# A change to a kernel

A Trainium2 kernel in Tile for eight cores. Each change is traced through the code before it is run; then its result is given, and at the end why.

## The inputs

From the reference program:

~~~python
D_MODEL = 2048
BATCH = 1
SEQ = 256
DEPTH = 1
D_MIX = D_MODEL
A_WIDTH = D_MIX // 2
A_HEADS = 8
A_HEAD_DIM = A_WIDTH // A_HEADS
IDX_HEADS = 16
IDX_DIM = 64
TOPK_MAX = 256
Q_BLOCK = 64
B_WIDTH = D_MIX - A_WIDTH
B_HEADS = 4
B_KEY_WIDTH = B_WIDTH // 2
B_DK = B_KEY_WIDTH // B_HEADS
B_DV = B_WIDTH // B_HEADS
GATE_RANK = 16
GATE_TEMP = 16.0
CHUNK = 64
NUM_BUCKETS = 32
MAX_DISTANCE = 128
EPS = 1e-6
IN_WIDTHS = (A_WIDTH, A_WIDTH, A_WIDTH, A_WIDTH,
             IDX_HEADS * IDX_DIM, IDX_DIM, IDX_HEADS,
             B_KEY_WIDTH, B_KEY_WIDTH, B_WIDTH, B_WIDTH,
             GATE_RANK)
IN_COLS = sum(IN_WIDTHS)
kernel_name = "hymba_dsa_gla_adaln_trunk"
_drawn_inputs = setup_float32
def setup_float32(seed: int = 0) -> dict:
    key = jax.random.key(0)
    ks = jax.random.split(key, 12)
    f32 = jnp.float32
    nrm = lambda k, shape, s: jax.random.normal(k, shape, f32) * s
    return {
        "x": nrm(ks[0], (BATCH, SEQ, D_MODEL), 1.0),
        "c": nrm(ks[1], (BATCH, D_MODEL), 1.0),
        "w_ada": nrm(ks[2], (DEPTH, D_MODEL, 3 * D_MODEL), 0.5 * D_MODEL ** -0.5),
        "b_ada": nrm(ks[3], (DEPTH, 3 * D_MODEL), 0.02),
        "norm_g": 1.0 + nrm(ks[4], (DEPTH, D_MODEL), 0.02),
        "w_in": nrm(ks[5], (DEPTH, D_MODEL, IN_COLS), D_MODEL ** -0.5),
        "w_alpha_up": nrm(ks[6], (DEPTH, GATE_RANK, B_KEY_WIDTH), GATE_RANK ** -0.5),
        "b_alpha": nrm(ks[7], (DEPTH, B_KEY_WIDTH), 0.02),
        "gla_g": 1.0 + nrm(ks[8], (DEPTH, B_DV), 0.02),
        "w_out": nrm(ks[9], (DEPTH, D_MIX, D_MODEL), D_MIX ** -0.5),
        "rel_bias": nrm(ks[10], (NUM_BUCKETS, A_HEADS), 0.5),
        "final_g": 1.0 + nrm(ks[11], (D_MODEL,), 0.02),
    }
def setup_float32(seed=0):
    import zlib
    import numpy as np
    out = dict(_drawn_inputs(seed))
    spreads = {}
    factors = {'b_ada': 3.811,
     'norm_g': 7.565,
     'b_alpha': 30.617,
     'gla_g': 33.376,
     'rel_bias': 3.618,
     'final_g': 8.644}
    for name, (base, spread) in spreads.items():
        noise = np.random.default_rng([zlib.crc32(name.encode()), seed]).standard_normal(out[name].shape)
        drawn = base * np.exp(spread * noise) if base else spread * noise
        out[name] = __import__('jax').numpy.asarray(drawn.astype(out[name].dtype))
    for name, factor in factors.items():
        out[name] = (out[name] * factor).astype(out[name].dtype)
    return out
def setup_inputs():
    return {k: jnp.asarray(v).astype(jnp.bfloat16) for k, v in setup_float32(0).items()}
~~~

## The kernel

This version passes the check below.

~~~python
import math
import numpy as np
from concourse import bass, mybir
from concourse import libnrt as L
BF = mybir.dt.bfloat16
F32 = mybir.dt.float32
SYNC = mybir.DependencyInfo(mybir.DependencyClass.Sync, mybir.DependencyReason.DATA)
ACT = mybir.ActivationFunctionType
OP = mybir.AluOpType
AX = mybir.AxisListType
GROUPS = [list(range(8))]
EIGHT = ("core_a", "core_b", "hbm")
NEG = -(2.0 ** 100)
TAKEN = -(2.0 ** 127)
CLAMP = 16.0 * 80.0
def input_shard_spec():
    return {
        "x": (None, None, EIGHT),
        "norm_g": (None, EIGHT),
        "w_alpha_up": (None, None, ("core_a", "core_b")),
        "b_alpha": (None, ("core_a", "core_b")),
        "gla_g": (None, "hbm"),
        "w_out": (None, None, EIGHT),
        "rel_bias": (None, EIGHT),
        "final_g": (EIGHT,),
    }
def bucket_bounds():
    d = np.arange(256)
    df = np.maximum(d, 1).astype(np.float32)
    large = 16 + (np.log(df / np.float32(16)) / np.float32(math.log(8.0)) * np.float32(16)).astype(np.int32)
    large = np.minimum(large, 31)
    return np.where(d < 16, d, large)
def onehot_table():
    b = bucket_bounds()
    t = np.zeros((33, 384), np.float32)
    for j in range(383):
        d = 255 - j
        if d >= 0:
            t[b[d], j] = 1.0
        else:
            t[32, j] = 1.0
    return t
def selection_table():
    t = np.zeros((128, 32), np.float32)
    for p in range(128):
        t[p, p % 32] = 1.0
    return t
def head_table():
    t = np.zeros((16, 16), np.float32)
    for c in range(4):
        for e in range(2):
            for g in range(2):
                t[4 * (2 * g + c // 2) + 2 * (c % 2) + e, 4 * c + 2 * g + e] = 1.0
    return t
def causal_table():
    t = np.where(np.arange(256)[None, :] <= np.arange(256)[:, None], 0.0, NEG).astype(np.float32)
    return t.reshape(2, 8, 16, 256).transpose(1, 0, 2, 3).reshape(256, 256).astype(mybir.dt.np(BF))
def decay_table():
    tri = np.zeros((128, 128), np.float32)
    for c in (0, 64):
        tri[c:c + 64, c:c + 64] = -np.triu(np.ones((64, 64)))
    mid, last = tri[:, [31, 95]], tri[:, [63, 127]]
    return np.concatenate([tri - np.repeat(mid, 64, axis=1), last - mid, last, mid], axis=1)
def packed_table():
    t = np.zeros((8, 128, 184), np.float32)
    t[:, :, 0:32] = selection_table()
    t[:, :, 32:166] = decay_table()
    t[:, 0:16, 166:182] = head_table()
    t[0::2, :, 182] = 128.0 ** -0.5
    t[1::2, :, 182] = 1.0
    for r in range(8):
        t[r, 2 * (r // 2):2 * (r // 2) + 2, 183] = 1.0 / 256.0
    return t.reshape(1024, 184)
def peer(arm, r):
    phys = L.logical_to_physical_core_id(arm.logical - arm.logical % 8 + r, arm.node_id_4)
    pa = L.PhysicalAddress.from_phys(phys, node_id=arm.node_id_4)
    return dict(pid=pa.pnc, routing_id=pa.rid, dma_engine_mask=L.get_dma_mask_from_physical(arm.pa.phys, phys))
def arrivals(arm, r):
    phys = L.logical_to_physical_core_id(arm.logical - arm.logical % 8 + r, arm.node_id_4)
    return L.get_dma_mask_from_physical(phys, arm.pa.phys).bit_count()
def kernel(tc, ins, outs):
    nc = tc.nc
    with (
        tc.sbuf_pool(name="sb", bufs=1) as sb,
        tc.tile_pool(name="ps", bufs=8, space=bass.MemoryType.PSUM) as ps,
        tc.tile_pool(name="dr", bufs=1, space=bass.MemoryType.DRAM) as dr,
    ):
        body(tc, nc, ins, outs[0], sb, ps, dr)
def body(tc, nc, ins, out, sb, ps, dr):
    pid = nc.sync.partition_id()
    pid_ve = nc.vector.partition_id()
    par = pid % 2
    pair = pid // 2
    PE, DVE, ACTE, POOL, SP = (nc.tensor, nc.vector, nc.scalar, nc.gpsimd, nc.sync)
    onehot_d = nc.inline_tensor(onehot_table().astype(mybir.dt.np(BF)), name="onehot_tab")
    pack_d = nc.inline_tensor(packed_table(), name="pack_tab")
    causal_d = nc.inline_tensor(causal_table(), name="causal_tab")
    def bank(name):
        return ps.tile([128, 512], F32, name=name, tag="b")
    def bank16(name):
        return ps.tile([128, 1024], BF, name=name, tag="b")
    def tile(name, shape, dt=F32):
        return sb.tile(shape, dt, name=name)
    modc = tile("modc", [128, 4])
    hown = tile("hown", [128, 2, 256], BF)
    hT = [tile(f"hT{b}", [128, 8, 256], BF) for b in range(2)]
    ssx = tile("ssx", [128, 2])
    ssxall = tile("ssxall", [128, 8, 2])
    zst = tile("zst", [128, 8, 2, 2, 16])
    zq8 = tile("zq8", [128, 8, 64])
    ikst = tile("ikst", [128, 32])
    bast = tile("bast", [32, 32], BF)
    ikall = tile("ikall", [128, 8, 2, 16])
    baall = tile("baall", [32, 8, 2, 16], BF)
    zbst = tile("zbst", [128, 2, 256], BF)
    zrx = tile("zrx", [128, 2, 256], BF)
    wsl = tile("wsl", [128, 2, 96], BF)
    sp = tile("sp", [96, 8, 32])
    spall = tile("spall", [96, 8, 32])
    qk = tile("qk", [128, 2, 256], BF)
    vst = tile("vst", [128, 2, 256], BF)
    vv = tile("vv", [128, 2, 2, 128], BF)
    xst = tile("xst", [128, 2, 256], BF)
    qk = tile("qk", [128, 2, 256], BF)
    gg = tile("gg", [128, 2, 256])
    msk = tile("msk", [32, 256], BF)
    mall = tile("mall", [128, 2, 256], BF)
    ssrow = tile("ssrow", [1, 256], BF)
    ssall = tile("ssall", [8, 256], BF)
    mixb = tile("mixb", [128, 256], BF)
    mixball = [tile(f"mixball{t}", [128, 8, 128], BF) for t in range(2)]
    mixa = tile("mixa", [128, 2, 128], BF)
    mixaall = [tile(f"mixaall{t}", [128, 8, 128], BF) for t in range(2)]
    zall = [tile(f"zall{t}", [128, 8, 256], BF) for t in range(2)]
    zssall = [tile(f"zssall{t}", [128, 8, 2]) for t in range(2)]
    shared = [t[:] for t in (ssxall, *hT, spall, zq8, ikall, baall, zrx, qk, vv, mall, ssall, *mixball, *mixaall, *zall, *zssall)]
    E = mybir.EngineType
    with (
        tc.manual_schedule(engines={E.PE, E.DVE, E.Activation, E.Pool, E.SP}),
        tc.collective(replica_groups=GROUPS, shared_outs=shared, sems=21) as cc,
    ):
        (S_XS, S_H0, S_H1, S_WS, S_Z, S_ZB, S_X, S_V, S_M, S_SS, S_MB0, S_MB1, S_MA0, S_MA1, S_O0, S_O1, S_Q0, S_Q1, S_IK, S_BA, LOC) = cc.sems
        sent = {r: 0 for r in range(8)}
        LINC = POOL.remote_dma_broadcast_local_sem_inc
        def bcast(dst, src, sem, **pat):
            for r in range(8):
                sent[r] += LINC
            return cc.remote_dma_broadcast_einops(dst, src, remote_sem=sem, local_sem=LOC, **pat)
        def exchange(sem, bufs, sends, wait=True):
            for arm in tc.SwitchCoreId([E.Pool], n=128):
                me = arm.logical % 8
                n = 0
                for r, dst, src in sends(me):
                    to = peer(arm, r)
                    cc.remote_dma(dst, src, remote_sem=sem, local_sem=LOC, **to)
                    n += to["dma_engine_mask"].bit_count()
                if arm.logical < 8:
                    sent[me] += n
                if wait:
                    arrived(arm, sem, bufs, sends)
        def arrived(arm, sem, bufs, sends):
            me = arm.logical % 8
            total = sum(arrivals(arm, s) for s in range(8) for r, _, _ in sends(s) if r == me)
            if total:
                cc.wait_inc(sem, total, acquire=bufs)
        def await_all(sem, bufs, sends):
            for arm in tc.SwitchCoreId([E.Pool], n=128):
                arrived(arm, sem, bufs, sends)
        flow = []
        def paced(inst, depth=5):
            if len(flow) >= depth:
                tc.add_manual_dep(inst.ins, flow[-depth], SYNC, reason="bounded number of loads in flight")
            flow.append(inst.ins.name)
        x_sb = tile("x_sb", [128, 2, 256], BF)
        crow = tile("crow", [16, 128], BF)
        brow = tile("brow", [1, 3, 256], BF)
        gcol = tile("gcol", [128, 2], BF)
        onehot = tile("onehot", [33, 384], BF)
        relb = tile("relb", [32, 1], BF)
        ACTE.dma_start(out=crow[:], in_=ins["c"][0].rearrange("(k p) -> k p", p=128))
        ACTE.dma_start(out=x_sb[:], in_=ins["x"][0].rearrange("(t p) d -> p t d", p=128))
        ACTE.preload_act_table_set("natural_log_exp_and_others")
        w_ada = ins["w_ada"][0].rearrange("(k p) c -> p k c", p=128)
        w_in = ins["w_in"][0].rearrange("(k p) c -> p k c", p=128)
        w_in_b = ins["w_in"][0].rearrange("(r b p) c -> p b r c", b=2, p=128)
        wss = tile("wss", [128, 16, 2, 256], BF)
        for kk in range(0, 16, 4):
            for j in range(2):
                paced(SP.dma_start(out=wss[:, kk:kk + 4, j, :],
                                   in_=w_ada[:, kk:kk + 4, bass.ds(pid * 256 + 2048 * j, 256)]), 5)
            if kk == 0:
                SP.dma_start(out=brow[:], in_=ins["b_ada"].rearrange("o (j c) -> o j c", j=3)[:, :, bass.ds(pid * 256, 256)])
            if kk == 4:
                SP.dma_start(out=gcol[:], in_=ins["norm_g"][0].rearrange("(k p) -> p k", p=128))
        SP.dma_start(out=wsl[:, :, 0:80], in_=w_in[:, bass.ds(pid * 2, 2), 5120:5200])
        SP.dma_start(out=wsl[:, :, 80:96], in_=w_in[:, bass.ds(pid * 2, 2), 8272:8288])
        ones = tile("ones", [128, 128], BF)
        DVE.memset(ones[:], 1.0)
        ones32 = tile("ones32", [128, 128])
        DVE.memset(ones32[:], 1.0)
        eps = tile("eps", [128, 1])
        DVE.memset(eps[:], 1e-6)
        qbias = tile("qbias", [128, 1])
        DVE.memset(qbias[:], -0.5 * math.log(128.0))
        ident = tile("ident", [128, 128], BF)
        POOL.affine_select(out=ident[:], in_=ones[:], pattern=[[-1, 128]], compare_op=OP.is_equal, fill=0.0,
                           base=0, channel_multiplier=1)
        relw = tile("relw", [33, 128], BF)
        POOL.memset(relw[:], NEG)
        walpha = tile("walpha", [33, 128], BF)
        POOL.memset(walpha[0:32], 0.0)
        ident32 = tile("ident32", [128, 128])
        DVE.tensor_copy(out=ident32[:], in_=ident[:])
        sq = tile("sq", [128, 2, 256], BF)
        for t in range(2):
            ACTE.activation(sq[:, t, :], x_sb[:, t, :], ACT.Square, accum_out=ssx[:, t:t + 1])
        cc.wait_inc(S_XS, bcast(ssxall[:], ssx[:], S_XS, repeat="R p f -> S p R f"), acquire=[ssxall[:]])
        for t in range(2):
            POOL.memset(zall[t][:], 0.0)
        wz, wx, wv, wy, wg, wo = (tile(n, [128, 16, 256], BF) for n in ("wz", "wx", "wv", "wy", "wg", "wo"))
        def load(dst, off, ks=(0, 4, 8, 12)):
            for k in ks:
                paced(SP.dma_start(out=dst[:, k:k + 4, :], in_=w_in_b[:, k // 8, k % 8:k % 8 + 4, bass.ds(off, 256)]))
        wz_off = pair * 256 + par * 1104 + 4096
        load(wz, wz_off, (0, 4, 8))
        csig = tile("csig", [16, 128])
        ACTE.activation(csig[:], crow[:], ACT.Exp, scale=-1.0)
        DVE.tensor_scalar(csig[:], csig[:], 1.0, None, OP.add)
        DVE.reciprocal(csig[:], csig[:])
        cact_r = tile("cact_r", [16, 128], BF)
        DVE.tensor_tensor(cact_r[:], csig[:], crow[:], OP.mult)
        pxt = bank16("pxt")
        for t in range(2):
            for b in range(2):
                PE.transpose(pxt[:, 256 * b + 128 * t:256 * b + 128 * (t + 1)], x_sb[:, t, 128 * b:128 * (b + 1)], ident[:])
        pcg = bank16("pcg")
        PE.transpose(pcg[:, 0:16], cact_r[:], ident[0:16, 0:16])
        cT = tile("cT", [128, 16], BF)
        DVE.tensor_copy(out=cT[:], in_=pcg[:, 0:16])
        pmod = bank("pmod")
        warm = bank("warm")
        def mod_cols(ks):
            for k in ks:
                for j in range(2):
                    for h in range(2):
                        c = 2 * j + h
                        PE.matmul(pmod[:, c:c + 1], lhsT=wss[:, k, j, 128 * h:128 * (h + 1)], rhs=cT[:, k:k + 1],
                                  start=(k == 0 and c == 0), stop=(k == 15 and c == 3))
                if k == 3:
                    for j in range(2):
                        for h in range(2):
                            PE.matmul(pmod[:, 2 * j + h:2 * j + h + 1], lhsT=brow[0:1, j, 128 * h:128 * (h + 1)],
                                      rhs=ones[0:1, 0:1], start=False, stop=False)
        def awake(n):
            for w in range(n):
                PE.matmul(warm[:], lhsT=wss[:, w, 0, 0:128], rhs=wss[:, w].rearrange("p a b -> p (a b)"), start=True, stop=True)
        mod_cols(range(0, 8))
        rsx = tile("rsx", [128, 2])
        rdg = tile("rdg", [128, 2, 128])
        rbc = tile("rbc", [128, 256])
        uT = tile("uT", [128, 2, 256])
        DVE.tensor_reduce(rsx[:], ssxall[:].rearrange("p r t -> p t r"), AX.X, OP.add)
        ACTE.activation(rsx[:], rsx[:], ACT.Ln, scale=1.0 / 2048, bias=eps[:, 0:1])
        ACTE.activation(rsx[:], rsx[:], ACT.Exp, scale=-0.5)
        for t in range(2):
            DVE.tensor_scalar(rdg[:, t, :], ident32[:], rsx[:, t:t + 1], None, OP.mult)
        prb = bank("prb")
        PE.matmul(prb[:, 0:256], lhsT=ones32[:], rhs=rdg[:].rearrange("p a b -> p (a b)"), start=True, stop=True)
        DVE.tensor_copy(out=rbc[:], in_=prb[:, 0:256])
        DVE.tensor_tensor(uT[:], pxt[:, 0:512].rearrange("p (b c) -> p b c", b=2),
                          rbc[:].unsqueeze(1).to_broadcast([128, 2, 256]), OP.mult)
        mod_cols(range(8, 12))
        awake(2)
        mod_cols(range(12, 16))
        DVE.scalar_tensor_tensor(out=modc[:, 0:2], in0=pmod[:, 2:4], scalar=1.0, in1=gcol[:], op0=OP.add, op1=OP.mult)
        DVE.tensor_copy(out=modc[:, 2:4], in_=pmod[:, 0:2])
        gates = {}
        def after(inst, gate):
            tc.add_manual_dep(inst.ins, gates[gate].ins.name, SYNC, reason="leave the queues to the exchange")
        DVE.tensor_scalar(hown[:, 0, :], uT[:, 0, :], modc[:, 0:1], modc[:, 2:3], OP.mult, OP.add)
        gates["h"] = ACTE.activation(hown[:, 1, :], uT[:, 1, :], ACT.Identity, bias=modc[:, 3:4], scale=modc[:, 1:2])
        for b in range(2):
            sem = (S_H0, S_H1)[b]
            cc.wait_inc(sem, bcast(hT[b][:], hown[:, b, :], sem, repeat="R p f -> S p R f"), acquire=[hT[b][:]])
        ACTE.dma_start(out=relb[:], in_=ins["rel_bias"][:, :])
        pack = tile("pack", [128, 184])
        causal = tile("causal", [32, 256], BF)
        glag = tile("glag", [128, 1], BF)
        fgb = tile("fgb", [128, 256], BF)
        ACTE.dma_start(out=onehot[:], in_=onehot_d[:, :])
        ACTE.dma_start(out=walpha[32:33, :], in_=ins["b_alpha"][:, :])
        ACTE.dma_start(out=glag[:], in_=ins["gla_g"].rearrange("o p -> p o"))
        ACTE.dma_start(out=walpha[16:32, :], in_=ins["w_alpha_up"][0])
        def by_rank(a):
            return a.rearrange("p (t r q) -> p r t q", t=2, r=8)
        awake(6)
        psm = bank("psm")
        for b in range(2):
            PE.matmul(psm[0:96, 0:256], lhsT=wsl[:, b, :], rhs=hown[:, b, :], start=(b == 0), stop=(b == 1))
        gates["s"] = DVE.tensor_copy(out=sp[:].rearrange("p r (t q) -> p r t q", t=2), in_=by_rank(psm[0:96, 0:256]))
        awake(1)
        cc.wait_inc(S_WS, bcast(spall[:], sp[:].rearrange("p r f -> p (r f)"), S_WS, rearrange="R p (S f) -> S p R f"), acquire=[spall[:]])
        POOL.tensor_copy(out=relw[0:32, :], in_=relb[:].to_broadcast([32, 128]))
        smc = tile("smc", [96, 32])
        DVE.tensor_reduce(smc[:], spall[:].rearrange("p r f -> p f r"), AX.X, OP.add)
        iwq = tile("iwq", [16, 32])
        for e in range(2):
            DVE.tensor_copy(out=ikst[64 * e:64 * (e + 1), :], in_=smc[0:64, :])
        DVE.tensor_copy(out=bast[:], in_=smc[64:96, :])
        gates["b"] = DVE.tensor_copy(out=iwq[:], in_=smc[64:80, :])
        cc.wait_inc(S_IK, bcast(ikall[:].rearrange("p r t q -> p r (t q)"), ikst[:], S_IK, repeat="R p f -> S p R f"), acquire=[ikall[:]])
        cc.wait_inc(S_BA, bcast(baall[:].rearrange("p r t q -> p r (t q)"), bast[:], S_BA, repeat="R p f -> S p R f"), acquire=[baall[:]])
        sel, ntri, hsel, xscale = pack[:, 0:32], pack[:, 32:166], pack[0:16, 166:182], pack[:, 182:183]
        brep = tile("brep", [128, 384], BF)
        bd = dr.tile([128, 384], BF, name="bd")
        wv_off = pair * 256 + par * 4176 + 2048
        held = SP.dma_start(out=wz[:, 12:16, :], in_=w_in_b[:, 1, 4:8, bass.ds(wz_off, 256)])
        after(held, "h")
        paced(held)
        held = SP.dma_start(out=wv[:, 0:4, :], in_=w_in_b[:, 0, 0:4, bass.ds(wv_off, 256)])
        after(held, "s")
        paced(held)
        load(wv, wv_off, (4,))
        SP.dma_start(out=pack[:], in_=pack_d[bass.ds(pid * 128, 128), :])
        SP.dma_start(out=causal[:], in_=causal_d[bass.ds(pid * 32, 32), :])
        held = SP.dma_start(out=wv[:, 8:12, :], in_=w_in_b[:, 1, 0:4, bass.ds(wv_off, 256)])
        after(held, "b")
        paced(held)
        def hk(k):
            return hT[k // 8][:, k % 8, :]
        def columns(ps_of, w, js, ks):
            for k in ks:
                for j in js:
                    p, first, last = ps_of(j)
                    PE.matmul(p, lhsT=w[:, k, 128 * j:128 * (j + 1)], rhs=hk(k),
                              start=(k == 0 and first), stop=(k == 15 and last))
        pz = [bank("pz0"), bank("pz1")]
        z_of = lambda j: (pz[j][:, 0:256], True, True)
        columns(z_of, wz, (0, 1), range(0, 12))
        pb = bank("pb")
        PE.matmul(pb[:, 0:384], lhsT=relw[:], rhs=onehot[:], start=True, stop=True)
        columns(z_of, wz, (0, 1), range(12, 16))
        ACTE.copy(out=zst[:, :, 0], in_=by_rank(pz[0][:, 0:256]))
        gates["z"] = DVE.tensor_copy(out=zst[:, :, 1], in_=by_rank(pz[1][:, 0:256]))
        ACTE.copy(out=zbst[:, 0], in_=pz[0][:, 0:256])
        DVE.tensor_copy(out=zbst[:, 1], in_=pz[1][:, 0:256])
        ACTE.copy(out=brep[:], in_=pb[:, 0:384])
        baT = tile("baT", [33, 2, 8, 16], BF)
        POOL.memset(baT[32:33], 1.0)
        ACTE.copy(out=baT[0:32], in_=baall[:].rearrange("p r t q -> p t r q"))
        def zb_sends(me):
            p, i = me // 2, me % 2
            return [(2 * (2 * (p % 2) + j) + e, zrx[:, p // 2], zbst[:, j])
                    for j in range(2) for e in range(2)] if i == 1 else []
        cc.wait_inc(S_Z, bcast(zq8[:], zst[:].rearrange("p r j t q -> p (r j t q)"), S_Z, rearrange="R p (S f) -> S p R f"),
                    acquire=[zq8[:]])
        exchange(S_ZB, [zrx[:]], zb_sends)
        held = SP.dma_start(out=wv[:, 12:16, :], in_=w_in_b[:, 1, 4:8, bass.ds(wv_off, 256)])
        after(held, "z")
        paced(held)
        load(wx, pair * 256 + par * 1024)
        pv = bank("pv")
        def v_proj(ks):
            for k in ks:
                for t in range(2):
                    PE.matmul(pv[:, 256 * t:256 * (t + 1)], lhsT=hk(k)[:, 128 * t:128 * (t + 1)], rhs=wv[:, k, :],
                              start=(k == 0 and t == 0), stop=(k == 15 and t == 1))
        v_proj(range(0, 5))
        v_proj(range(5, 8))
        piw = bank("piw")
        for c in range(4):
            PE.matmul(piw[32 * c:32 * (c + 1), 0:4], lhsT=iwq[:], rhs=hsel[:, 4 * c:4 * (c + 1)],
                      start=True, stop=True)
        ppre = bank("ppre")
        for t in range(2):
            s = slice(128 * t, 128 * (t + 1))
            PE.matmul(ppre[:, s], lhsT=baT[:, t].rearrange("p r q -> p (r q)"), rhs=walpha[:], start=(t == 0), stop=(t == 1))
        meanw = tile("meanw", [8, 128], BF)
        zq = tile("zq", [128, 4, 64])
        DVE.tensor_copy(out=zq[:], in_=zq8[:].rearrange("p (a b) f -> p a b f", b=2)[:, :, 0, :])
        iwp = tile("iwp", [128, 4])
        DVE.tensor_copy(out=iwp[:], in_=piw[:, 0:4])
        POOL.tensor_copy(out=meanw[:], in_=pack[0:8, 183:184].to_broadcast([8, 128]))
        rl = tile("rl", [128, 4, 256])
        psc = [bank(f"psc{i}") for i in range(4)]
        for g in range(2):
            for e in range(2):
                PE.matmul(psc[2 * g + e][:, 0:256], lhsT=zq[64 * e:64 * (e + 1), 2 * g:2 * g + 2, :].rearrange("p a b -> p (a b)"),
                          rhs=ikall[64 * e:64 * (e + 1)].rearrange("p r t q -> p t r q"), start=True, stop=True)
        la = tile("la", [128, 256])
        lr = tile("lr", [128, 256])
        lm = tile("lm", [128, 256])
        ACTE.activation(la[:], ppre[:, 0:256], ACT.Abs)
        ACTE.activation(la[:], la[:], ACT.Exp, scale=-1.0)
        acc = tile("acc", [128, 256])
        DVE.tensor_scalar(acc[:], psc[0][:, 0:256], 0.0, iwp[:, 0:1], OP.max, OP.mult)
        for i in (1, 2, 3):
            ACTE.activation(rl[:, i, :], psc[i][:, 0:256], ACT.Relu)
            DVE.scalar_tensor_tensor(out=acc[:], in0=rl[:, i, :], scalar=iwp[:, i:i + 1], in1=acc[:], op0=OP.mult, op1=OP.add)
        ACTE.activation(lr[:], ppre[:, 0:256], ACT.Relu, scale=-1.0)
        ACTE.activation(la[:], la[:], ACT.Ln, bias=1.0)
        POOL.tensor_tensor(lm[:], la[:], lr[:], OP.add)
        v_proj(range(8, 14))
        psel = bank("psel")
        PE.matmul(psel[0:32, 0:256], lhsT=ident[0:32, 0:32], rhs=causal[:], start=True, stop=False)
        PE.matmul(psel[0:32, 0:256], lhsT=sel, rhs=acc[:], start=False, stop=True)
        pbc = bank("pbc")
        for t in range(2):
            PE.matmul(pbc[:, 134 * t:134 * (t + 1)], lhsT=lm[:, 128 * t:128 * (t + 1)], rhs=ntri, start=True, stop=True)
        v_proj(range(14, 16))
        def load_wy(j, off, ks):
            for k in ks:
                yield SP.dma_start(out=wy[:, k:k + 4, 128 * j:128 * (j + 1)],
                                   in_=w_in_b[:, k // 8, k % 8:k % 8 + 4, bass.ds(pid * 128 + off, 128)])
        for inst in load_wy(1, 7248, (0, 4, 8, 12)):
            paced(inst)
        SP.dma_start(out=bd[:], in_=brep[:])
        for k in range(0, 16, 4):
            paced(SP.dma_start(out=wg[:, k:k + 4, :], in_=w_ada[:, k:k + 4, bass.ds(pid * 256 + 4096, 256)]))
        tb = tile("tb", [128, 256], BF)
        skew = bd[:].rearrange("p j -> (p j)")[127:127 + 383 * 128].rearrange("(p j) -> p j", j=383)
        SP.dma_start(out=tb[:], in_=skew[:, 0:256])
        SP.dma_start(out=fgb[:], in_=ins["final_g"].rearrange("(o p) -> o p", o=1).to_broadcast([128, 256]))
        for inst in load_wy(0, 3072, (0, 4)):
            paced(inst, 4)
        bc = tile("bc", [128, 2, 134])
        dd = tile("dd", [128, 2, 128])
        ACTE.copy(out=bc[:], in_=pbc[:, 0:268].rearrange("p (a b) -> p a b", a=2))
        work = tile("work", [32, 256])
        top = tile("top", [32, 8, 8])
        for i in range(8):
            src = work[:] if i else psel[0:32, 0:256]
            DVE.max(out=top[:, i, :], in_=src)
            DVE.match_replace(out=work[:], in_to_replace=top[:, i, :], in_values=src, imm_value=TAKEN)
            if i == 0:
                DVE.tensor_scalar(dd[:], bc[:, :, 0:128], CLAMP, -CLAMP, OP.min, OP.max)
        DVE.tensor_scalar(msk[:], work[:], TAKEN, NEG, OP.not_equal, OP.mult)
        wlm = tile("wlm", [128, 3, 2, 2])
        def v_sends(me):
            p, i = me // 2, me % 2
            return [(2 * p + j, vv[:, i, t, :], vst[:, t, 128 * j:128 * (j + 1)]) for j in range(2) for t in range(2)]
        ACTE.activation(wlm[:].rearrange("p w t c -> p t w c"), bc[:, :, 128:134].rearrange("p t (w c) -> p t w c", w=3), ACT.Exp, scale=1.0 / 16)
        wl = wlm[:].rearrange("p w t c -> p w (t c)")
        ddf = dd[:].rearrange("p a b -> p (a b)")
        eq = tile("eq", [128, 256])
        ek = tile("ek", [128, 256])
        qt = tile("qt", [128, 256], BF)
        kd = tile("kd", [128, 384], BF)
        qd = tile("qd", [128, 256], BF)
        kt = tile("kt", [128, 256], BF)
        ACTE.activation(ek[:], ddf, ACT.Exp, scale=-1.0 / 16)
        ACTE.activation(eq[:], ddf, ACT.Exp, scale=1.0 / 16, bias=qbias[:, 0:1])
        POOL.tensor_tensor(kt[:], ek[:], zrx[:, 1], OP.mult)
        POOL.tensor_tensor(qt[:], eq[:], zrx[:, 0], OP.mult)
        ACTE.copy(out=vst[:], in_=pv[:].rearrange("p (j t) -> p j t", j=2))
        wk = tile("wk", [128, 2, 2])
        ACTE.activation(wk[:, 0, 0:1], wlm[:, 0, 0, 0:1], ACT.Copy, scale=wlm[:, 1, 0, 1:2])
        ACTE.copy(out=wk[:, 0, 1:2], in_=wlm[:, 0, 0, 1:2])
        ACTE.activation(wk[:, 1, :], wk[:, 0, :], ACT.Copy, scale=wlm[:, 1, 1, 0:1])
        exchange(S_V, [vv[:]], v_sends, wait=False)
        kd_w = ((0, wk[:, 0, 0:1]), (1, wk[:, 0, 1:2]), (0, wk[:, 1, 0:1]), (1, wk[:, 1, 1:2]), (0, wl[:, 0, 0:1]), (2, wl[:, 0, 2:3]))
        for n, (j, w) in enumerate(kd_w):
            if n < 4:
                ACTE.activation(kd[:, 64 * n:64 * (n + 1)], kt[:, 64 * j:64 * (j + 1)], ACT.Copy, scale=w)
            else:
                POOL.tensor_scalar(kd[:, 64 * n:64 * (n + 1)], kt[:, 64 * j:64 * (j + 1)], w, None, OP.mult)
        for j in range(1, 4):
            c = slice(64 * j, 64 * (j + 1))
            ACTE.activation(qd[:, c], qt[:, c], ACT.Copy, scale=wl[:, 2, j:j + 1])
        px = [bank("px0"), bank("px1")]
        x_of = lambda j: (px[j][:, 0:256], True, True)
        await_all(S_V, [vv[:]], v_sends)
        columns(x_of, wx, (0, 1), range(0, 12))
        pkt = bank16("pkt")
        for n in range(2):
            PE.transpose(pkt[:, 128 * n:128 * (n + 1)], kd[:, 128 * n:128 * (n + 1)], ident[:])
            PE.transpose(pkt[0:64, 256 + 128 * n:384 + 128 * n], kd[:, 256 + 64 * n:320 + 64 * n], ident[:])
        pat = bank("pat")
        for t in range(2):
            s = slice(128 * t, 128 * (t + 1))
            PE.matmul(pat[:, s], lhsT=kt[:, s], rhs=qt[:, s], start=True, stop=True)
        ktT = tile("ktT", [128, 4, 128], BF)
        atf = tile("atf", [128, 2, 128], BF)
        ACTE.copy(out=ktT[:, 0:2], in_=pkt[:, 0:256].rearrange("p (a b) -> p a b", a=2))
        ACTE.copy(out=ktT[0:64, 2:4], in_=pkt[0:64, 256:512].rearrange("p (a b) -> p a b", a=2))
        ACTE.copy(out=atf[:], in_=pat[:, 0:256].rearrange("p (a b) -> p a b", a=2))
        atm = tile("atm", [128, 2, 128], BF)
        for t in range(2):
            POOL.affine_select(out=atm[:, t, :], in_=atf[:, t, :], pattern=[[1, 128]], compare_op=OP.is_ge, fill=0.0,
                               base=0, channel_multiplier=-1)
        POOL.memset(atm[0:64, :, 64:128], 0.0)
        columns(x_of, wx, (0, 1), range(12, 15))
        gcf = tile("gcf", [128, 1])
        stm = tile("stm", [128, 3, 128], BF)
        pu = bank("pu")
        PE.matmul(pu[:, 0:128], lhsT=ktT[0:64, 2, :], rhs=vv[0:64, 1, 0, :], start=True, stop=False)
        PE.matmul(pu[:, 128:256], lhsT=ktT[:, 0, :], rhs=vv[:, 1, 0, :], start=False, stop=False)
        PE.matmul(pu[:, 256:384], lhsT=ktT[:, 1, :], rhs=vv[:, 1, 0, :], start=False, stop=False)
        PE.matmul(pu[:, 256:384], lhsT=ktT[0:64, 3, :], rhs=vv[0:64, 1, 1, :], start=False, stop=True)
        ACTE.copy(out=stm[:], in_=pu[:, 0:384].rearrange("p (a b) -> p a b", a=3))
        ACTE.copy(out=gcf[:], in_=glag[:])
        columns(x_of, wx, (0, 1), range(15, 16))
        ACTE.activation(xst[:, 0, :], px[0][:, 0:256], ACT.Copy, scale=xscale)
        DVE.tensor_scalar(xst[:, 1, :], px[1][:, 0:256], xscale, None, OP.mult)
        def x_sends(me):
            p, i = me // 2, me % 2
            return [(2 * p + j, qk[:, i, :], xst[:, j, :]) for j in range(2)]
        inc = sum(bcast(mall[:, t, :], msk[16 * t:16 * (t + 1), :], S_M, repeat="R q s -> S (R q) s") for t in range(2))
        exchange(S_X, [qk[:]], x_sends, wait=False)
        py1 = bank("py1")
        y_of = lambda j: (py1[:, 0:256], True, True)
        sge = tile("sge", [128, 2, 256])
        def silu(p, j, c):
            ACTE.activation(sge[:, j, c], p, ACT.Exp, scale=-1.0)
            ACTE.activation(sge[:, j, c], sge[:, j, c], ACT.Ln, bias=1.0)
            ACTE.activation(sge[:, j, c], sge[:, j, c], ACT.Exp, scale=-1.0)
        columns(y_of, wy, (1,), range(0, 2))
        po = bank("po")
        for t in range(2):
            s = slice(128 * t, 128 * (t + 1))
            PE.matmul(po[:, s], lhsT=vv[:, 1, t, :], rhs=atm[:, t, :], start=(t == 0), stop=False)
        for j in (1, 2, 3):
            s = slice(64 * j, 64 * (j + 1))
            PE.matmul(po[:, s], lhsT=stm[:, j - 1, :], rhs=qd[:, s], start=False, stop=(j == 3))
        osq = tile("osq", [128, 256], BF)
        og = tile("og", [128, 256])
        ACTE.activation(osq[:], po[:, 0:256], ACT.Square)
        columns(y_of, wy, (1,), range(2, 7))
        pss = bank("pss")
        gates["x"] = PE.matmul(pss[0:1, 0:256], lhsT=ones[:, 0:1], rhs=osq[:], start=True, stop=True)
        for n, inst in enumerate(load_wy(0, 3072, (8, 12))):
            if n == 0:
                after(inst, "x")
            paced(inst, 4)
        gates["ss"] = ACTE.copy(out=ssrow[:], in_=pss[0:1, 0:256])
        inc_ss = bcast(ssall[:], ssrow[:], S_SS, repeat="R p f -> S (R p) f")
        await_all(S_X, [qk[:]], x_sends)
        cc.wait_inc(S_M, inc, acquire=[mall[:]])
        cc.wait_inc(S_SS, inc_ss, acquire=[ssall[:]])
        tbm = tile("tbm", [128, 2, 256], BF)
        DVE.tensor_tensor(tbm[:, 0, 0:128], mall[:, 0, 0:128], tb[:, 128:256], OP.add)
        DVE.tensor_tensor(tbm[:, 1, :], mall[:, 1, :], tb[:], OP.add)
        py0 = [bank("py00"), bank("py01")]
        def y0(t, ks):
            for k in ks:
                PE.matmul(py0[t][:, 0:128], lhsT=wy[:, k, 0:128], rhs=hk(k)[:, 128 * t:128 * (t + 1)],
                          start=(k == 0), stop=(k == 15))
        nmx = tile("nmx", [128, 2])
        sm = tile("sm", [128, 2])
        pr = tile("pr", [128, 384], BF)
        dg = tile("dg", [128, 2, 128], BF)
        pT = tile("pT", [128, 384], BF)
        lsl = [slice(0, 128), slice(128, 384)]
        plg = [bank("plg0"), bank("plg1")]
        def logits(t):
            n = 128 * (t + 1)
            PE.matmul(plg[t][:, 0:n], lhsT=ident[:], rhs=tbm[:, t, 0:n], start=True, stop=False)
            PE.matmul(plg[t][:, 0:n], lhsT=qk[:, 0, 128 * t:128 * (t + 1)], rhs=qk[:, 1, 0:n], start=False, stop=True)
        def weights(t):
            n = 128 * (t + 1)
            DVE.tensor_reduce(nmx[:, t:t + 1], plg[t][:, 0:n], AX.X, OP.max, negate=True)
            ACTE.activation(pr[:, lsl[t]], plg[t][:, 0:n], ACT.Exp, bias=nmx[:, t:t + 1], accum_out=sm[:, t:t + 1])
        def inverse(t):
            DVE.reciprocal(sm[:, t:t + 1], sm[:, t:t + 1])
            DVE.tensor_scalar(dg[:, t, :], ident[:], sm[:, t:t + 1], None, OP.mult)
        pgt = bank("pgt")
        def gate_columns(ks):
            for k in ks:
                for h in range(2):
                    PE.matmul(pgt[:, h:h + 1], lhsT=wg[:, k, 128 * h:128 * (h + 1)], rhs=cT[:, k:k + 1],
                              start=(k == 0 and h == 0), stop=False)
        ppt = [bank("ppt0"), bank("ppt1")]
        poa = [bank("poa0"), bank("poa1")]
        def turn(t, copy):
            n = 128 * (t + 1)
            for b in range(t + 1):
                PE.matmul(ppt[t][:, 128 * b:128 * (b + 1)], lhsT=pr[:, 128 * (t + b):128 * (t + b + 1)], rhs=dg[:, t, :],
                          start=(b == 0), stop=(b == t))
            copy(out=pT[:, lsl[t]], in_=ppt[t][:, 0:n])
        def apply(t):
            for b in range(t + 1):
                PE.matmul(poa[t][:, 0:128], lhsT=vv[:, 0, b, :], rhs=pT[:, 128 * (t + b):128 * (t + b + 1)],
                          start=(b == 0), stop=(b == t))
        def mix(t):
            c = slice(128 * t, 128 * (t + 1))
            DVE.tensor_tensor(gg[:, 0, c], py0[t][:, 0:128], sge[:, 0, c], OP.mult)
            DVE.tensor_tensor(mixa[:, t, :], poa[t][:, 0:128], gg[:, 0, c], OP.mult)
        def gated(k, n=4, eng=DVE):
            eng.tensor_tensor(wog[:, k:k + n, :], wo[:, k:k + n, :], gbc[:].unsqueeze(1).to_broadcast([128, n, 256]), OP.mult)
        c0 = slice(0, 128)
        c1 = slice(128, 256)
        rr = tile("rr", [128, 256])
        gtc = tile("gtc", [128, 2])
        gdg = tile("gdg", [128, 2, 128], BF)
        gbc = tile("gbc", [128, 256], BF)
        wog = tile("wog", [128, 16, 256], BF)
        columns(y_of, wy, (1,), range(7, 16))
        gate_columns(range(0, 10))
        pms = bank("pms")
        PE.matmul(pms[:, 0:256], lhsT=meanw[:], rhs=ssall[:], start=True, stop=True)
        logits(0)
        logits(1)
        gate_columns(range(10, 16))
        for h in range(2):
            PE.matmul(pgt[:, h:h + 1], lhsT=brow[0:1, 2, 128 * h:128 * (h + 1)], rhs=ones[0:1, 0:1],
                      start=False, stop=(h == 1))
        ACTE.activation(sge[:, 1], py1[:, 0:256], ACT.Exp, scale=-1.0)
        ACTE.activation(sge[:, 1], sge[:, 1], ACT.Ln, bias=1.0)
        ACTE.activation(rr[:], pms[:, 0:256], ACT.Ln, bias=eps[:, 0:1])
        ACTE.activation(rr[:], rr[:], ACT.Exp, scale=-0.5)
        ACTE.copy(out=gtc[:], in_=pgt[:, 0:2])
        weights(0)
        ACTE.activation(sge[:, 1], sge[:, 1], ACT.Exp, scale=-1.0)
        weights(1)
        DVE.scalar_tensor_tensor(out=og[:], in0=po[:, 0:256], scalar=gcf[:, 0:1], in1=rr[:], op0=OP.mult, op1=OP.mult)
        DVE.reciprocal(sm[:, 0:1], sm[:, 0:1])
        DVE.tensor_tensor(gg[:, 1, :], py1[:, 0:256], og[:], OP.mult)
        for h in range(2):
            POOL.tensor_scalar(gdg[:, h, :], ident[:], gtc[:, h:h + 1], None, OP.mult)
        DVE.tensor_scalar(dg[:, 0, :], ident[:], sm[:, 0:1], None, OP.mult)
        def spread(t):
            c = slice(128 * t, 128 * (t + 1))
            return bcast(mixball[t][:], mixb[:, c], (S_MB0, S_MB1)[t], repeat="R p f -> S p R f")
        def mixed(t):
            return bcast(mixaall[t][:], mixa[:, t, :], (S_MA0, S_MA1)[t], repeat="R p f -> S p R f")
        gates["mb"] = DVE.tensor_tensor(mixb[:], gg[:, 1, :], sge[:, 1, :], OP.mult)
        inc_b0 = spread(0)
        y0(0, range(0, 14))
        wo_v = ins["w_out"][0].rearrange("(k p) c -> p k c", p=128)
        for k, n in ((8, 4), (12, 4), (0, 4), (4, 2), (6, 2)):
            inst = SP.dma_start(out=wo[:, k:k + n, :], in_=wo_v[:, k:k + n, :])
            if k == 8:
                after(inst, "ss")
            if k == 4:
                after(inst, "mb")
            paced(inst, 4)
        y0(0, range(14, 16))
        y0(1, range(0, 4))
        ACTE.activation(sge[:, 0, c0], py0[0][:, 0:128], ACT.Exp, scale=-1.0)
        ACTE.activation(sge[:, 0, c0], sge[:, 0, c0], ACT.Ln, bias=1.0)
        pg = bank("pg")
        PE.matmul(pg[:, 0:256], lhsT=ones[:], rhs=gdg[:].rearrange("p a b -> p (a b)"), start=True, stop=True)
        ACTE.copy(out=gbc[:], in_=pg[:, 0:256])
        turn(0, ACTE.copy)
        ACTE.activation(sge[:, 0, c0], sge[:, 0, c0], ACT.Exp, scale=-1.0)
        inverse(1)
        y0(1, range(4, 14))
        turn(1, ACTE.copy)
        y0(1, range(14, 16))
        apply(0)
        pyo = [[bank(f"pyo{t}{h}") for h in range(2)] for t in range(2)]
        halves = [slice(0, 128), slice(128, 256)]
        def wo_x(t):
            for h in range(2):
                PE.matmul(pyo[t][h][:, 0:128], lhsT=ident[:], rhs=x_sb[:, t, halves[h]], start=True, stop=False)
        wo_x(0)
        def wo_b(t, rs=range(8)):
            for r in rs:
                for h in range(2):
                    PE.matmul(pyo[t][h][:, 0:128], lhsT=mixball[t][:, r, :], rhs=wog[:, 8 + r, halves[h]], start=False, stop=False)
        wo_x(1)
        gated(14, 2, POOL)
        gated(8, 2)
        DVE.tensor_tensor(gg[:, 0, c0], py0[0][:, 0:128], sge[:, 0, c0], OP.mult)
        gated(10, 2)
        cc.wait_inc(S_MB0, inc_b0, acquire=[mixball[0][:]])
        wo_b(0, range(0, 4))
        apply(1)
        DVE.tensor_tensor(mixa[:, 0, :], poa[0][:, 0:128], gg[:, 0, c0], OP.mult)
        gated(12, 2)
        inc_a0 = mixed(0)
        inc_b1 = spread(1)
        silu(py0[1][:, 0:128], 0, c1)
        gated(0)
        DVE.tensor_tensor(gg[:, 0, c1], py0[1][:, 0:128], sge[:, 0, c1], OP.mult)
        gated(4, 2)
        gated(6, 2)
        DVE.tensor_tensor(mixa[:, 1, :], poa[1][:, 0:128], gg[:, 0, c1], OP.mult)
        inc_a1 = mixed(1)
        cc.wait_inc(S_MA0, inc_a0, acquire=[mixaall[0][:]])
        cc.wait_inc(S_MB1, inc_b1, acquire=[mixball[1][:]])
        cc.wait_inc(S_MA1, inc_a1, acquire=[mixaall[1][:]])
        def wo_a(t, parts):
            for rs, hs in parts:
                for h in hs:
                    for r in rs:
                        PE.matmul(pyo[t][h][:, 0:128], lhsT=mixaall[t][:, r, :], rhs=wog[:, r, halves[h]], start=False, stop=(r == 7))
        zss = tile("zss", [128, 2, 2])
        zsq = tile("zsq", [128, 256], BF)
        fs = tile("fs", [128, 2])
        res = tile("res", [128, 2, 2048], BF)
        out_v = out[0].rearrange("(t p) d -> p t d", p=128)
        def o_sends(t, hs=(0, 1)):
            return lambda me: [(0, zall[t][:, me, halves[h]], zall[t][:, 0, halves[h]]) for h in hs] if me else []
        def scaled(t, h):
            DVE.tensor_tensor(zall[t][:, 0, halves[h]], pyo[t][h][:, 0:128], fgb[:, halves[h]], OP.mult)
        def send(t, h):
            exchange((S_O0, S_O1)[t], [zall[t][:]], o_sends(t, (h,)), wait=False)
        def gather(t, h):
            scaled(t, h)
            send(t, h)
        def squares(t, h):
            ACTE.activation(zsq[:, halves[h]], pyo[t][h][:, 0:128], ACT.Square, accum_out=zss[:, t, h:h + 1])
        def sums(t):
            return bcast(zssall[t][:], zss[:, t, :], (S_Q0, S_Q1)[t], repeat="R p f -> S p R f")
        def scale_of(t):
            DVE.tensor_reduce(fs[:, t:t + 1], zssall[t][:].rearrange("p r h -> p (r h)"), AX.X, OP.add)
            ACTE.activation(fs[:, t:t + 1], fs[:, t:t + 1], ACT.Ln, scale=1.0 / 2048, bias=eps[:, 0:1])
            ACTE.activation(fs[:, t:t + 1], fs[:, t:t + 1], ACT.Exp, scale=-0.5)
        def result(t, a, n, m):
            r_v = res[:, t, :].rearrange("p (r c) -> p r c", r=8)
            f = fs[:, t:t + 1]
            DVE.tensor_scalar(r_v[:, a:a + n], zall[t][:, a:a + n], f, None, OP.mult)
            if m:
                ACTE.activation(r_v[:, a + n:a + n + m], zall[t][:, a + n:a + n + m], ACT.Copy, scale=f)
            SP.dma_start(out=out_v[:, t, 256 * a:256 * (a + n + m)], in_=res[:, t, 256 * a:256 * (a + n + m)])
        wo_b(0, range(4, 8))
        wo_a(0, ((range(0, 4), (0, 1)), (range(4, 8), (0,)), (range(4, 8), (1,))))
        wo_b(1)
        wo_a(1, ((range(0, 8), (0,)), (range(0, 8), (1,))))
        for h in range(2):
            gather(0, h)
            squares(0, h)
        cc.wait_inc(S_Q0, sums(0), acquire=[zssall[0][:]])
        scale_of(0)
        gather(1, 0)
        squares(1, 0)
        await_all(S_O0, [zall[0][:]], o_sends(0))
        gather(1, 1)
        squares(1, 1)
        result(0, 0, 4, 0)
        cc.wait_inc(S_Q1, sums(1), acquire=[zssall[1][:]])
        result(0, 4, 4, 0)
        scale_of(1)
        await_all(S_O1, [zall[1][:]], o_sends(1))
        result(1, 0, 2, 0)
        result(1, 2, 2, 0)
        result(1, 4, 1, 1)
        result(1, 6, 2, 0)
        for arm in tc.SwitchCoreId([E.Pool], n=128):
            cc.wait_inc(LOC, sent[arm.logical % 8], block_collective=True)
~~~

## The check

Each version is built for the chip and then run in the instruction-level simulator with its race detector on. The run must end, and the outputs must be finite and agree with the reference within bounds. A version can fail by a data race, a semaphore race, a deadlock, NaN or inf, wrong values, a read of memory that it has not written, or a refusal by the build. The simulator fills memory that was never written with NaN and refuses most reads of bytes that still belong to an earlier tile. Tile gives a tile its slot at its first write; tiles of one tag take their slots in the order in which the code first writes them, while other ready work may be reordered; a deadlock over slots is found when the kernel is built.

## Change 1, to the kernel above

~~~diff
--- before.py
+++ after.py
@@ -610,13 +610,13 @@
         ACTE.activation(rr[:], rr[:], ACT.Exp, scale=-0.5)
         ACTE.copy(out=gtc[:], in_=pgt[:, 0:2])
         weights(0)
+        ACTE.activation(gdg[:, 1, :], ident[:], ACT.Copy, scale=gtc[:, 1:2])
         ACTE.activation(sge[:, 1], sge[:, 1], ACT.Exp, scale=-1.0)
         weights(1)
         DVE.scalar_tensor_tensor(out=og[:], in0=po[:, 0:256], scalar=gcf[:, 0:1], in1=rr[:], op0=OP.mult, op1=OP.mult)
         DVE.reciprocal(sm[:, 0:1], sm[:, 0:1])
         DVE.tensor_tensor(gg[:, 1, :], py1[:, 0:256], og[:], OP.mult)
-        for h in range(2):
-            POOL.tensor_scalar(gdg[:, h, :], ident[:], gtc[:, h:h + 1], None, OP.mult)
+        POOL.tensor_scalar(gdg[:, 0, :], ident[:], gtc[:, 0:1], None, OP.mult)
         DVE.tensor_scalar(dg[:, 0, :], ident[:], sm[:, 0:1], None, OP.mult)
         def spread(t):
             c = slice(128 * t, 128 * (t + 1))
@@ -637,10 +637,10 @@
         y0(0, range(14, 16))
         y0(1, range(0, 4))
         ACTE.activation(sge[:, 0, c0], py0[0][:, 0:128], ACT.Exp, scale=-1.0)
-        ACTE.activation(sge[:, 0, c0], sge[:, 0, c0], ACT.Ln, bias=1.0)
         pg = bank("pg")
         PE.matmul(pg[:, 0:256], lhsT=ones[:], rhs=gdg[:].rearrange("p a b -> p (a b)"), start=True, stop=True)
         ACTE.copy(out=gbc[:], in_=pg[:, 0:256])
+        ACTE.activation(sge[:, 0, c0], sge[:, 0, c0], ACT.Ln, bias=1.0)
         turn(0, ACTE.copy)
         ACTE.activation(sge[:, 0, c0], sge[:, 0, c0], ACT.Exp, scale=-1.0)
         inverse(1)
@@ -662,20 +662,21 @@
         gated(14, 2, POOL)
         gated(8, 2)
         DVE.tensor_tensor(gg[:, 0, c0], py0[0][:, 0:128], sge[:, 0, c0], OP.mult)
-        gated(10, 2)
         cc.wait_inc(S_MB0, inc_b0, acquire=[mixball[0][:]])
         wo_b(0, range(0, 4))
         apply(1)
         DVE.tensor_tensor(mixa[:, 0, :], poa[0][:, 0:128], gg[:, 0, c0], OP.mult)
+        gated(10, 2)
         gated(12, 2)
         inc_a0 = mixed(0)
         inc_b1 = spread(1)
+        gated(2, 2, POOL)
         silu(py0[1][:, 0:128], 0, c1)
-        gated(0)
+        gated(0, 2)
         DVE.tensor_tensor(gg[:, 0, c1], py0[1][:, 0:128], sge[:, 0, c1], OP.mult)
         gated(4, 2)
+        DVE.tensor_tensor(mixa[:, 1, :], poa[1][:, 0:128], gg[:, 0, c1], OP.mult)
         gated(6, 2)
-        DVE.tensor_tensor(mixa[:, 1, :], poa[1][:, 0:128], gg[:, 0, c1], OP.mult)
         inc_a1 = mixed(1)
         cc.wait_inc(S_MA0, inc_a0, acquire=[mixaall[0][:]])
         cc.wait_inc(S_MB1, inc_b1, acquire=[mixball[1][:]])
~~~

### Trace

1. The diff, hunk by hunk.
 - Hunk 1: `gdg[:, 1, :]` is now written by ACTE from `ident` with scale `gtc[:, 1:2]`, placed between `weights(0)` and the `sge[:, 1]` Exp. POOL keeps only `gdg[:, 0, :]`.
 - Hunk 2: the Ln on `sge[:, 0, c0]` moves after the `gbc` copy on ACTE.
 - Hunk 3: `gated(10, 2)` moves after the `mixa[:, 0, :]` product; `gated(2, 2, POOL)` is added after `spread(1)`; `gated(0)` (4 slices) becomes `gated(0, 2)`; the `mixa[:, 1, :]` product moves ahead of `gated(6, 2)`.
 - No tag, bank, semaphore or shape of a tile changes.

2. Hunk 1, operands. `ident` is [128,128] BF in SBUF, `gdg[:, 1, :]` is [128,128] BF, `gtc[:, 1:2]` is an F32 [128,1] column. The kernel uses the same form in `ACTE.activation(qd[:, c], qt[:, c], ACT.Copy, scale=wl[:, 2, j:j + 1])`. The Trainium skill's ScalarE page says scale may be a per-partition pointer operand. Legal.

3. Hunk 1, read after write on one engine. Is `gtc` complete when ACTE reads it as scale? The writer is `ACTE.copy(out=gtc[:], in_=pgt[:, 0:2])`, then `weights(0)` puts one ACTE Exp between them. The VectorE page says a same-engine scalar operand can be read stale without a semaphore, ScalarE included. Tile tracks RAW dependencies from tile accesses and emits the semaphores; `manual_schedule` fixes order, and existing code such as the `rsx` Ln followed by its Exp has the same dependence inside the same block with no hand-written wait. `gtc` and `gdg` are not in `shared`, so ordinary tracking covers them.

4. Could hunk 1 make a cycle on ACTE? The new instruction needs only `gtc` (earlier on ACTE) and `ident`. It waits on nothing later. The two halves of `gdg` are disjoint: bytes 0–255 and 256–511 per partition. The reader, `PE.matmul(pg[:, 0:256], lhsT=ones[:], rhs=gdg...)`, comes later in the code, so it depends on both POOL and ACTE. Values equal ident times the gate either way, rounded to BF.

5. Hunk 2. The Ln reads what the Exp just above wrote; the next user is the third activation, Exp with scale -1, after `turn(0, ACTE.copy)`. Order Exp, Ln, Exp survives. The `gbc` copy waits on `pg`, which waits on `gdg`; PE reaches `pg` after `y0(1, range(0, 4))`. None of these needs the Ln. On PE, `turn(0)` needs `pr` and `dg[:, 0, :]`, both independent of it. Slot order: `pg` is first written by PE at the same place, so the "b" tag sequence is unchanged; `py00` is still read last by the `gg[:, 0, c0]` product.

6. Hunk 3, coverage of `wog`. Before: 14–15, 8–9, 10–11, 12–13, 0–3, 4–5, 6–7. Now: POOL 14–15 and 2–3; DVE 8–9, 10–11, 12–13, 0–1, 4–5, 6–7. All sixteen slices are written once. The readers `wo_b` use 8–15 and `wo_a` use 0–7.

7. Is `wog` 10–11 written before its first reader in code order? `cc.wait_inc(S_MB0...)` is followed by `wo_b(0, range(0, 4))`, which reads `wog[:, 8 + r]` for r = 0, 1, 2, 3, that is slices 8, 9, 10, 11. `gated(10, 2)` now stands after that call and after `apply(1)`. At r = 0 and 1 the slices 8, 9 come from `gated(8, 2)`, written earlier. At r = 2 the matmul reads `wog[:, 10, 0:128]`, and no earlier line writes slices 10 or 11: the POOL call wrote 14–15.

8. Would tracking order the later write first? Dependencies follow the traced program: the read precedes the write, so only a WAR edge results, with `gated(10, 2)` waiting on the matmul. `wog` has one tile with bufs=1 and is never written elsewhere. Thus r = 2 and 3 read never-written bytes on every schedule, which the simulator holds as NaN; the builder could refuse earlier only by a rule not printed.

9. Remaining places. `gated(2, 2, POOL)` reads `wo` and `gbc`, both SBUF, and the same form serves `gated(14, 2, POOL)`. It sits on POOL after the `mixed(0)` and `spread(1)` calls and before `mixed(1)`; it needs the `wo` load at 0–3, issued on SP, and delays only. `mixa[:, 1, :]` depends on `gg[:, 0, c1]`, just above, and `poa[1]` from `apply(1)`; its early position frees that bank sooner. `wo_a` starts after all of 0–7.

10. Ranking. The only fault is in step 7, certain on every schedule: `wo_b(0, range(0, 4))` reads slices 10 and 11 of `wog` before `gated(10, 2)` writes them. The forecast is a read of unwritten memory, met at that matmul before any NaN reaches an output.

Verdict before the run: it reads memory that it has not written, or goes out of bounds (chance of passing: 3 in 100).

### Result

The version read memory that it had not written, or went out of bounds.

~~~text
concourse.bass_interp.WorkerFailure: Worker process crashed during simulation: 3 (exit code 1), 4 (exit code 1), 5 (exit code 1), 7 (exit code 1), 8 (exit code 1)
Worker 3 raised RuntimeError: Attempt to read data for sbuf tensor wog_2068 (id: 118) accessed memory that's uninitialized
(The other workers' errors are in this exception's `raised`, and on stderr.)
~~~

## Trying a fix

Step 7 found this fault: the message's `wog_2068`, "memory that's uninitialized", is the tile `wog` whose slices 10 and 11 `wo_b(0, range(0, 4))` reads before `gated(10, 2)` stands in the code. Worker 3 is one of five crashed workers listed. The repair must put that write ahead of `wo_b`.

~~~diff
--- before.py
+++ after.py
@@ -663,9 +663,9 @@
         gated(8, 2)
         DVE.tensor_tensor(gg[:, 0, c0], py0[0][:, 0:128], sge[:, 0, c0], OP.mult)
+        gated(10, 2)
         cc.wait_inc(S_MB0, inc_b0, acquire=[mixball[0][:]])
         wo_b(0, range(0, 4))
         apply(1)
         DVE.tensor_tensor(mixa[:, 0, :], poa[0][:, 0:128], gg[:, 0, c0], OP.mult)
-        gated(10, 2)
         gated(12, 2)
         inc_a0 = mixed(0)
~~~

With `gated(10, 2)` back before `wo_b(0, range(0, 4))`, slices 8 to 11 are written before r = 0 to 3 read them; 12 to 15 precede `wo_b(0, range(4, 8))` and 0 to 7 precede `wo_a`. The other moves stay. The remaining risk is something the crash hid: the ACTE write of `gdg[:, 1, :]`, or the POOL call `gated(2, 2, POOL)` placed between the sends. Neither adds a bank or a count, so a pass is likely. Chance of passing: 91 in 100.

The patched version passed the check.

The run confirms that with `gated(10, 2)` back above `wo_b(0, range(0, 4))` every slice of `wog` is written before it is read; the patched version was not run on a chip. It cures the fault and gives up one move: the `mixa[:, 0, :]` product no longer comes ahead of `gated(10, 2)` on DVE. The remaining moves passed together, so none is proven alone.

## Why change 1 failed

The deciding rule is that a read waits only for writes traced above it; a write traced below it gains only a wait for the reader. It comes from Tile's tracking of the code's accesses. Before the change, `gated(10, 2)` stood directly before `cc.wait_inc(S_MB0, inc_b0, ...)`, ahead of the matmuls.

By the code a chip would be harmed too: PE would accumulate leftover SBUF bytes into `pyo[0]`, and so into the output.

The trace in hindsight. The forecast was right. Step 7 decided it, by matching each slice that r = 0 to 3 reads with its writer. Step 8 holds as well: the later write gains only a WAR edge. Step 6's count of sixteen slices, each written once, is true but could not show the fault.

The run settles step 8's doubt whether the builder might refuse first: the failure came during simulation. The patched version keeps hunks 1 and 2, `gated(2, 2, POOL)` and the earlier `mixa[:, 1, :]` product, so its pass supports the closures in steps 2 to 5 and 9, taken together.

To carry over. When a change moves one piece of a buffer's piecewise writes later, or a read of the buffer earlier, list the slices each affected read covers and find the writer of each above it in the code. Covering the whole buffer in total is not enough, because Tile will not order a read after a write traced below it.
